# A change to a kernel

A Trainium2 kernel in Tile for eight cores. Each change is traced through the code before it is run; then its result is given, and at the end why.

## The inputs

From the reference program:

~~~python
D_MODEL = 1024
BATCH = 1
SEQ = 256
DEPTH = 2
N_HEADS = 16
N_KV_HEADS = 4
HEAD_DIM = D_MODEL // N_HEADS
KV_GROUP = N_HEADS // N_KV_HEADS
QKV_DIM = (N_HEADS + 2 * N_KV_HEADS) * HEAD_DIM
SCALE = HEAD_DIM ** -0.5
GRID_W = 64
ROPE_THETA = 10000.0
ROPE_AXIS_DIM = HEAD_DIM // 2
Q_BLOCK = 128
WINDOW = 128
N_MIXERS = 2
N_REL_BUCKETS = 32
REL_MAX_DIST = 128
N_GROUPS = 4
EXPERTS_PER_GROUP = 4
N_EXPERTS = N_GROUPS * EXPERTS_PER_GROUP
TOP_K_IN_GROUP = 2
D_EXPERT = D_MODEL // 2
NORM_EPS = 1e-6
NEG_INF = -1e30
kernel_name = 'hybrid_axial_window_gqa_hier_moe_encoder'
_drawn_inputs = setup_float32
def setup_float32(seed: int = 0) -> dict:
    key = jax.random.key(0)
    ks = jax.random.split(key, 16)
    f32 = jnp.float32
    nrm = lambda k, shape, scale: jax.random.normal(k, shape, f32) * scale
    return {
        'x': nrm(ks[0], (BATCH, SEQ, D_MODEL), 1.0),
        'ln_mix': 1.0 + nrm(ks[1], (DEPTH, D_MODEL), 0.02),
        'w_qkv': nrm(ks[2], (DEPTH, D_MODEL, QKV_DIM), D_MODEL ** -0.5),
        'q_norm': 1.0 + nrm(ks[3], (DEPTH, HEAD_DIM), 0.02),
        'k_norm': 1.0 + nrm(ks[4], (DEPTH, HEAD_DIM), 0.02),
        'w_o': nrm(ks[5], (DEPTH, N_HEADS * HEAD_DIM, D_MODEL), (N_HEADS * HEAD_DIM) ** -0.5),
        'rel_bias': nrm(ks[6], (N_HEADS, N_REL_BUCKETS), 0.5),
        'sinks': nrm(ks[7], (DEPTH // N_MIXERS, N_HEADS), 0.5),
        'ln_ffn': 1.0 + nrm(ks[8], (DEPTH, D_MODEL), 0.02),
        'w_group': nrm(ks[9], (DEPTH, D_MODEL, N_GROUPS), D_MODEL ** -0.5),
        'w_expert': nrm(ks[10], (DEPTH, D_MODEL, N_EXPERTS), D_MODEL ** -0.5),
        'w1': nrm(ks[11], (DEPTH, N_EXPERTS, D_MODEL, D_EXPERT), D_MODEL ** -0.5),
        'w3': nrm(ks[12], (DEPTH, N_EXPERTS, D_MODEL, D_EXPERT), D_MODEL ** -0.5),
        'w2': nrm(ks[13], (DEPTH, N_EXPERTS, D_EXPERT, D_MODEL), D_EXPERT ** -0.5),
    }
def setup_float32(seed=0):
    import zlib
    import numpy as np
    out = dict(_drawn_inputs(seed))
    spreads = {}
    factors = {'ln_mix': 8.0, 'q_norm': 3.485, 'k_norm': 8.0, 'sinks': 8.0}
    for name, (base, spread) in spreads.items():
        noise = np.random.default_rng([zlib.crc32(name.encode()), seed]).standard_normal(out[name].shape)
        drawn = base * np.exp(spread * noise) if base else spread * noise
        out[name] = __import__('jax').numpy.asarray(drawn.astype(out[name].dtype))
    for name, factor in factors.items():
        out[name] = (out[name] * factor).astype(out[name].dtype)
    return out
def setup_inputs():
    return {k: jnp.asarray(v).astype(jnp.bfloat16) for k, v in setup_float32(0).items()}
~~~

## The kernel

This version passes the check below. Parts that the changes do not touch are left out, as marked.

~~~python
import math
import numpy as np
import ml_dtypes
import concourse.bass as bass
from concourse import mybir
F32 = mybir.dt.float32
F16 = mybir.dt.float16
BF = mybir.dt.bfloat16
ACT = mybir.ActivationFunctionType
# ... lines 10 to 17 stand in the diff
    return {
        "x": (None, SHARD8, None),
        "rel_bias": (SHARD8, None),
        "sinks": (None, SHARD8),
        "w1": (None, SHARD8, None, None),
# ... lines 23 to 25 left out
def _t5_bucket(rel):
    nb, max_exact = 16, 8
    ret = np.where(rel > 0, nb, 0)
    n = np.abs(rel)
    large = max_exact + (
        np.log(np.maximum(n, 1).astype(np.float32) / np.float32(max_exact))
        / np.float32(math.log(128 / max_exact))
        * np.float32(nb - max_exact)
    ).astype(np.int32)
    large = np.minimum(large, nb - 1)
    return ret + np.where(n < max_exact, n, large)
def _constants():
    p = np.arange(128)
    ident = np.eye(128, dtype=np.float32)
    d = p % 64
    rot = (d // 32) * 32 + ((d % 32) + 16) % 32 + (p // 64) * 64
    rotm = np.zeros((128, 128), np.float32)
    rotm[rot, p] = 1.0
    block = (p[:, None] // 64 == p[None, :] // 64).astype(np.float32)
    pos = np.arange(256)
    row, col = pos // 64, pos % 64
    fr = 10000.0 ** (-(np.arange(16, dtype=np.float32) * 2.0 / 32.0))
    ar, ac = row[:, None] * fr[None], col[:, None] * fr[None]
    cos = np.concatenate([np.cos(ar), np.cos(ar), np.cos(ac), np.cos(ac)], 1).astype(np.float32).T
    sin = np.concatenate([-np.sin(ar), np.sin(ar), -np.sin(ac), np.sin(ac)], 1).astype(np.float32).T
    cos = np.concatenate([cos, cos], 0)
    sin = np.concatenate([sin, sin], 0)[rot]
    f32 = np.concatenate([cos, sin], 1)
    perm = np.zeros((128, 128), np.float32)
    T, jj, q = p // 64, (p // 16) % 4, p % 16
    perm[p, 32 * jj + 16 * T + q] = 1.0
    upper = (p[:, None] <= p[None, :]).astype(np.float32)
    iota = np.tile(np.arange(1, C + 1, dtype=np.float32), (128, 1))
    rel = np.arange(512) - 255
    onehot = np.zeros((33, 512), np.float32)
    bk = _t5_bucket(rel)
    for u in range(512):
        if abs(rel[u]) <= 128:
            onehot[bk[u], u] = 1.0
        else:
# ... lines 66 to 78 stand in the diff
    cf32, conehot, cb16 = _constants()
    d_f32 = nc.inline_tensor(cf32, name="k_f32")
    d_one = nc.inline_tensor(conehot, name="k_one")
    d_b16 = nc.inline_tensor(cb16, name="k_b16")
    d_tv = nc.dram_tensor("tv_scratch", [2, 512], BF)
    ET = mybir.EngineType
    with (
        tc.sbuf_pool(name="w", bufs=1) as wp,
        tc.sbuf_pool(name="k", bufs=1) as kp,
        tc.sbuf_pool(name="x", bufs=1) as xp,
# ... lines 89 to 91 left out
    ):
        def bank(dt=F32, n=512):
            return pp.tile([128, n], dt, name="bank", tag="bank")
        r_hi = xp.tile([128, 8, 256], BF, name="r_hi")
        r_lo = xp.tile([128, 8, 256], BF, name="r_lo")
# ... lines 97 to 109 stand in the diff
        nc.vector.memset(wz[:], 1.0)
        xrow = sp.tile([32, 1024], BF, name="xrow", tag="pt")
        nc.sync.dma_start(out=xrow[:], in_=ins["x"][0])
        nc.sync.dma_start(out=kb[:, 0:128], in_=d_b16[:, 0:128])
        nc.scalar.dma_start(out=gvec[0:16, :], in_=ins["ln_mix"][:, :].rearrange("i (k c) -> (i k) c", c=128))
        nc.scalar.dma_start(out=gvec[16:32, :], in_=ins["ln_ffn"][:, :].rearrange("i (k c) -> (i k) c", c=128))
        nc.scalar.dma_start(out=kb[:, 128:640], in_=d_b16[:, 128:640])
        nc.vector.memset(qvec[:], 0.0)
        for w, u, nm in ((0, 0, "q_norm"), (0, 1, "q_norm"), (1, 0, "k_norm")):
            nc.gpsimd.dma_start(out=qvec[2 * w : 2 * w + 2, 64 * u : 64 * u + 64], in_=ins[nm][:, :])
        nc.scalar.preload_act_table_set("natural_log_exp_and_others")
        idb, bcb, rotb, blockb = (kb[:, 128 * i : 128 * i + 128] for i in range(4))
        flipb = kb[:, 640:768]
        pid = nc.sync.partition_id()
        kvh = pid // 2
        wqkv = wp.tile([128, 8, 256], BF, name="wqkv")
        wo = wp.tile([128, 8, 1024], BF, name="wo")
        w1, w3, w2 = [], [], []
        for i in range(2):
            w1.append(wp.tile([128, 2, 8, 512], BF, name=f"w1{i}"))
            w3.append(wp.tile([128, 2, 8, 512], BF, name=f"w3{i}"))
            w2.append(wp.tile([128, 2, 4, 1024], BF, name=f"w2{i}"))
        def load_qkv(i):
            src = ins["w_qkv"][i].rearrange("(k p) c -> p k c", p=128)
            return [
                (wqkv[:, :, 0:128], src[:, :, bass.ds(pid * 128, 128)]),
                (wqkv[:, :, 128:192], src[:, :, bass.ds(kvh * 64 + 1024, 64)]),
                (wqkv[:, :, 192:256], src[:, :, bass.ds(kvh * 64 + 1280, 64)]),
            ]
        def load_wo(i):
            src = ins["w_o"][i].rearrange("(k p) c -> p k c", p=128)
            return [(wo[:, k, :], src[:, k, :]) for k in range(8)]
        def load_w13(i):
            ls = []
            for e in range(2):
                for wt, nm in ((w1, "w1"), (w3, "w3")):
                    src = ins[nm][i, e].rearrange("(k p) c -> p k c", p=128)
                    ls += [(wt[i][:, e, k : k + 2, :], src[:, k : k + 2, :]) for k in range(0, 8, 2)]
# ... lines 148 to 156 stand in the diff
            return ls
        def after(inst, dep, why):
            tc.add_manual_dep(
                inst.ins,
# ... lines 161 to 165 left out
        def stream(pieces, dep=None):
            for out, src in pieces:
                d = nc.sync.dma_start(out=out, in_=src)
                if dep is not None:
                    after(d, dep, "weights behind the exchange")
                    dep = None
                if len(in_flight) >= DEPTH:
                    after(d, in_flight[-DEPTH], "few weight loads in flight")
                in_flight.append(d)
# ... lines 175 to 181 stand in the diff
        rbt = kp.tile([33, 2], BF, name="rbt")
        oneh = kp.tile([33, 512], BF, name="oneh")
        rot32, block32, sel32 = km[:, 0:128], km[:, 128:256], km[:, 256:384]
        ident32 = km[:, 384:512]
        cosT, sinT = kf[:, 0:256], kf[:, 256:512]
        perm16, upper16 = kh[:, 0:128], kh[:, 128:256]
        iota16 = kh[:, 256 : 256 + C]
        ident16, ones16 = kh[:, 256 + C : 384 + C], kh[:, 384 + C : 512 + C]
        eps = kp.tile([128, 1], F32, name="eps")
        ones32 = kp.tile([128, 128], F32, name="ones32")
        onesb = kp.tile([1, 128], BF, name="onesb")
# ... lines 193 to 199 stand in the diff
        def warm(n, cols=512):
            for _ in range(n):
                nc.tensor.matmul(warm_ps[:, 0:cols], wz[:, 0:128], wz[:, 0:cols], start=True, stop=True)
        def constant_loads():
# ... lines 204 to 213 stand in the diff
                nc.gpsimd.dma_start(out=wrb[:, i, :, 4:20], in_=ins["w_expert"][i].rearrange("(k p) g -> p k g", p=128))
        def bias_loads():
            for i in range(1, 2):
                nc.gpsimd.dma_start(out=wrb[:, i, :, 0:4], in_=ins["w_group"][i].rearrange("(k p) g -> p k g", p=128))
                nc.gpsimd.dma_start(out=wrb[:, i, :, 4:20], in_=ins["w_expert"][i].rearrange("(k p) g -> p k g", p=128))
# ... lines 219 to 221 left out
            nc.gpsimd.dma_start(out=oneh[:], in_=d_one[:, :])
        def ffn_constants():
            gp = bank()
            nc.tensor.matmul(gp[:], bcb[0:4], grow[:].rearrange("j v c -> j (v c)"), start=True, stop=True)
# ... lines 226 to 235 stand in the diff
            skp = bank()
            nc.tensor.matmul(skp[:, 0:2], onesb[:], sinkb[:], start=True, stop=True)
            nc.scalar.copy(sink[:], skp[:, 0:2])
            nc.gpsimd.dma_start(out=d_tv[:, :], in_=tvs[:])
        def bias_tiles():
# ... lines 241 to 247 stand in the diff
            def send(out_ap, in_ap, **kw):
                s = next(sems)
                inc = cc.remote_dma_broadcast_einops(out_ap, in_ap, remote_sem=s, **kw)
                cc.wait_inc(s, inc, acquire=[out_ap])
            stream(load_qkv(0))
            nc.vector.memset(ones32[:], 1.0)
            nc.vector.memset(onesb[:], 1.0)
            nc.vector.memset(rbt[:], -1e30)
            nc.vector.memset(ones16, 1.0)
            xres = xin
            xT = None
            nc.gpsimd.tensor_copy(out=km[:, 0:384], in_=kb[:, 256:640])
            nc.gpsimd.tensor_copy(out=ident32, in_=idb)
            warm(W_START)
            xTp = bank(BF, 1024)
# ... lines 263 to 265 left out
            gTp = bank(BF, 1024)
            nc.tensor.transpose(gTp[:, 0:32], gvec[:], idb[0:32, 0:32])
            nc.scalar.copy(gT[:, 0:32], gTp[:, 0:32])
            def evacuate(n, dst, src):
                if n % 2:
                    nc.scalar.copy(dst, src)
                else:
                    nc.vector.tensor_copy(out=dst, in_=src)
            shp = lambda ap: ap.rearrange("p (b j t) -> p b j t", b=2, j=4)
            flat = lambda ap: ap.rearrange("p b j t -> p (b j t)")
            for L in range(2):
# ... lines 277 to 282 left out
                if L == 0:
                    xT = sp.tile([128, 2, 4, 32], F32, name="xT", bufs=2)
                    nc.scalar.copy(flat(xT[:]), xTp[:, 0:256])
                    nc.vector.tensor_mul(hhi[:], shp(xTp[:, 0:256]), gmix)
                else:
                    x2 = sp.tile([128, 2, 4, 32], F32, name="xT", bufs=2)
                    nc.vector.tensor_add(flat(x2[:]), flat(xT[:]), sT[:, 0:256])
                    xT = x2
                    nc.vector.tensor_mul(hhi[:], xT[:], gmix)
                send(r_hi[:], flat(hhi[:]), repeat="R p f -> S p R f")
                nc.vector.tensor_mul(h32[:], xT[:], gmix)
                nc.vector.tensor_sub(hlo[:], h32[:], hhi[:])
                send(r_lo[:], flat(hlo[:]), repeat="R p f -> S p R f")
                sqx = sp.tile([128, 8, 32], F32, name="sqx")
                nc.scalar.activation(sqx[:].rearrange("p k t -> p (k t)"), flat(xT[:]), ACT.Square)
                ssp = bank()
# ... lines 299 to 301 left out
                nc.scalar.copy(ssr[:], ssp[0:1, 0:32])
                send(r_ss[:], ssr[:], repeat="R p f -> S p R f")
                if L == 0:
                    constant_loads()
                    warm(W_QKV)
                    nc.tensor.transpose(gTp[:, 32:36], qvec[:], idb[0:4, 0:4])
                    nc.scalar.copy(gT[:, 32:36], gTp[:, 32:36])
                    nc.vector.tensor_scalar_mul(gT[:, 32:34], gT[:, 32:34], 0.125)
                else:
                    bias_tiles()
# ... lines 312 to 334 stand in the diff
                ssf = r_ss[:].rearrange("p r t -> p (r t)")
# ... lines 336 to 383 stand in the diff
                            nc.tensor.matmul(
# ... lines 385 to 408 stand in the diff
                            sc[hd][:, 256 * i : 256 * i + 256],
                            qt[64 * hd : 64 * hd + 64, 128 * i : 128 * i + 128],
                            kt[64 * hd : 64 * hd + 64, :],
                            start=L == 0,
                            stop=True,
# ... lines 414 to 426 stand in the diff
                    nc.vector.tensor_reduce(
                        nm[:, hs], sc[hd][:].rearrange("p (i k) -> p i k", i=2), axis=AX.X, op=ALU.max, negate=L == 0
# ... lines 429 to 489 stand in the diff
                        nc.tensor.matmul(nat[:, 0:256], perm16, r_y[:, r, :], start=r == 0, stop=r == 7)
                    x2 = sp.tile([128, 256], F32, name="xres", bufs=2)
                    nc.vector.tensor_add(x2[:], xres[:], nat[:, 0:256])
                    xres = x2
# ... lines 494 to 500 stand in the diff
                    for j in range(4):
                        mm = nc.tensor.matmul(
                            wn[32 * j : 32 * j + 32, 0:256],
                            r_o[:, r, :],
# ... lines 505 to 508 left out
                        first_o = first_o or mm
# ... lines 510 to 513 left out
                ss = sp.tile([128, 1], F32, name="ss")
                nc.scalar.activation(junk[:], xres[:], ACT.Square, accum_out=ss[:])
                xg32 = sp.tile([128, 256], F32, name="xg32")
                nc.vector.tensor_mul(xg32[:], xres[:], gln[:, L, :])
                warm(2)
                for cb in range(2):
                    nc.tensor.transpose(xtp[:, 128 * cb : 128 * cb + 128], xres[:, 128 * cb : 128 * cb + 128], ident32)
# ... lines 521 to 586 stand in the diff
                    pg = sp.tile([128, 2, 2, C], F16, name="pg", bufs=2)
                    pw = sp.tile([128, 2, 2, C], F16, name="pw", bufs=2)
                    te = lambda ap: ap.rearrange("p T e -> p (T e)").unsqueeze(2).to_broadcast([128, 4, C])
                    tes = lambda ap: ap.rearrange("p T e s -> p (T e) s")
                    nc.vector.tensor_tensor(
                        tes(pg[:]), iota16.unsqueeze(1).to_broadcast([128, 4, C]), te(psl[:]), op=ALU.is_equal
                    )
                    nc.gpsimd.tensor_mul(tes(pw[:]), tes(pg[:]), te(r_c[:]))
                    return pg, pw
                yall = sp.tile([128, 2, 1024], F16, name="yall")
                pg, pw = onehots()
                nc.vector.reduce_max(count[96:128, :], pps[96:128, 2:4], axis=AX.X)
                nc.vector.tensor_scalar(flag[96:128, :], count[96:128, :], C, None, op0=ALU.is_gt)
                xg = sp.tile([128, 8, 128], BF, name="xg")
                for b in range(4):
                    gp = bank()
                    for k in (2 * b, 2 * b + 1):
                        for T in range(2):
                            nc.tensor.matmul(
                                gp[:, 128 * (k % 2) : 128 * (k % 2) + 128],
                                r_h[:, 2 * (k // 2) + T, 128 * (k % 2) : 128 * (k % 2) + 128],
                                pg[:, T].rearrange("p e s -> p (e s)"),
                                start=T == 0,
                                stop=T == 1,
                            )
                    dst = xg[:, 2 * b : 2 * b + 2, :].rearrange("p b s -> p (b s)")
                    if b % 2:
                        nc.scalar.copy(dst, gp[:, 0:256])
                    else:
                        nc.vector.tensor_copy(out=dst, in_=gp[:, 0:256])
# ... lines 617 to 664 left out
                with tc.If(full > C):
# ... lines 666 to 675 left out
                    with tc.For_i(1, (full + (C - 1)) // C):
# ... lines 677 to 701 left out
                        with tc.For_i(0, 2) as e:
                            with tc.For_i(0, 4) as m:
# ... lines 704 to 715 left out
                                nc.vector.tensor_mul(
                                    hidr[:, bass.ds(4 * e + m, 1), :].rearrange("p o s -> p (o s)"), si[:, 0:C], h13[1][:, 0:C]
                                )
                        yr = sp.tile([128, 1024], F16, name="yr", tag="pe")
                        with tc.For_i(0, 4) as n:
                            for e in range(2):
                                yp = bank()
                                for m in range(4):
                                    nc.tensor.matmul(
                                        yp[0:C, 0:256],
                                        hidr[:, 4 * e + m, :],
                                        w2[L][:, e, m, bass.ds(256 * n, 256)],
# ... lines 728 to 730 left out
                                nc.vector.tensor_copy(out=yr[C * e : C * e + C, bass.ds(256 * n, 256)], in_=yp[0:C, 0:256])
                        for T in range(2):
                            for n in range(2):
                                zp = bank()
                                cs = slice(512 * n, 512 * n + 512)
                                nc.tensor.matmul(zp[:], pwtr[:, T], yr[:, cs], start=True, stop=True)
                                nc.vector.tensor_add(yall[:, T, cs], yall[:, T, cs], zp[:])
                    nc.scalar.preload_act_table_set("natural_log_exp_and_others")
                for T in range(2):
                    ys = sp.tile([128, 1024], F16, name="ys", bufs=2)
                    for n in range(2):
                        zp = bank()
                        src = yall[:, bass.ds(over, 1), 512 * n : 512 * n + 512] if T else yall[:, 0:1, 512 * n : 512 * n + 512]
                        nc.tensor.matmul(zp[:], pwt[:, T], src.rearrange("p o c -> p (o c)"), start=True, stop=True)
                        evacuate(n, ys[:, 512 * n : 512 * n + 512], zp[:])
# ... lines 746 to 752 stand in the diff
                        for r in range(8):
                            mm = nc.tensor.matmul(
                                sT[:, 128 * cb : 128 * cb + 128],
                                r_y[:, r, 128 * cb : 128 * cb + 128],
# ... lines 757 to 760 left out
                else:
                    xo = sp.tile([128, 256], BF, name="xo")
                    for u in range(2):
                        us = slice(64 * u, 64 * u + 64)
                        nat = bank()
                        for r in range(8):
                            nc.tensor.matmul(nat[us, 0:256], perm16[:, us], r_y[:, r, :], start=r == 0, stop=r == 7)
                        nc.vector.tensor_add(xo[us, :], xres[us, :], nat[us, 0:256])
                        send(r_out[us], xo[us, :], repeat="R p f -> S p R f")
            dst = outs[0][0].rearrange("(r t) (j c) -> j t r c", t=32, j=4)
            for j in range(4):
                (nc.scalar if j % 2 else nc.sync).dma_start(out=dst[j], in_=r_out[32 * j : 32 * j + 32])
~~~

## The check

Each version is built for the chip and then run in the instruction-level simulator with its race detector on. The run must end, and the outputs must be finite and agree with the reference within bounds. A version can fail by a data race, a semaphore race, a deadlock, NaN or inf, wrong values, a read of memory that it has not written, or a refusal by the build. The simulator fills memory that was never written with NaN and refuses most reads of bytes that still belong to an earlier tile. Tile gives a tile its slot at its first write; tiles of one tag take their slots in the order in which the code first writes them, while other ready work may be reordered; a deadlock over slots is found when the kernel is built.

## Change 1, to the kernel above

~~~diff
--- before.py
+++ after.py
@@ -10,8 +10,10 @@
 ALU = mybir.AluOpType
 AX = mybir.AxisListType
 GROUPS = [list(range(8))]
-W_START, W_QKV, W_QKV2, W_NORM, W_NORM2, W_SOFT, W_UNIT, W_WO, W_ROUTE, W_SLOT, W_SUM = 7, 4, 8, 1, 2, 3, 1, 5, 7, 3, 8
+W_START, W_QKV, W_QKV2, W_NORM, W_NORM2, W_SOFT, W_UNIT, W_WO, W_WO2, W_ROUTE, W_SLOT, W_SUM, W_SUM2 = 7, 4, 5, 1, 1, 3, 1, 5, 3, 6, 3, 7, 8
 DEPTH = 4
+A_END, B_END = 9, 14
+APART = 2.0**83
 C = 64
 SHARD8 = ("core_a", "core_b", "hbm")
 def input_shard_spec():
@@ -66,13 +68,9 @@
             onehot[32, u] = 1.0
     bc = np.zeros((128, 128), np.float32)
     bc[0:4] = (p // 32)[None, :] == np.arange(4)[:, None]
-    sk = np.zeros((128, 384), np.float32)
-    for n in range(4):
-        sk[n, 128 * (n % 2) : 128 * (n % 2) + 128] = 1.0
-        sk[n, 256 + 64 * (n // 2) : 320 + 64 * (n // 2)] = 1.0
     t32 = p % 32
     sel = (t32[:, None] == t32[None, :]).astype(np.float32)
-    b16 = np.concatenate([ident, bc, rotm, block, sel, ident[::-1], perm, upper, iota, sk], 1).astype(ml_dtypes.bfloat16)
+    b16 = np.concatenate([ident, bc, rotm, block, sel, ident[::-1], perm, upper, iota], 1).astype(ml_dtypes.bfloat16)
     return f32, onehot.astype(ml_dtypes.bfloat16), b16
 def kernel(tc, ins, outs):
     nc = tc.nc
@@ -97,13 +95,14 @@
         r_ss = xp.tile([1, 8, 32], F32, name="r_ss")
         r_o = xp.tile([128, 8, 32], F16, name="r_o")
         r_h = xp.tile([128, 8, 256], BF, name="r_h")
+        r_m = xp.tile([128, 2, 2], F16, name="r_m")
         r_c = xp.tile([128, 2, 2], F32, name="r_c")
         r_y = xp.tile([128, 8, 256], F16, name="r_y")
         r_out = xp.tile([128, 8, 256], BF, name="r_out")
-        shared = [b[:] for b in (r_hi, r_lo, r_ss, r_o, r_h, r_c, r_y, r_out)]
+        shared = [b[:] for b in (r_hi, r_lo, r_ss, r_o, r_h, r_m, r_c, r_y, r_out)]
         warm_ps = wps.tile([128, 512], F32, name="warm_ps")
         xin = kp.tile([128, 256], BF, name="xin")
-        kb = kp.tile([128, 8 * 128 + C + 384], BF, name="kb")
+        kb = kp.tile([128, 8 * 128 + C], BF, name="kb")
         gvec = kp.tile([32, 128], BF, name="gvec")
         qvec = kp.tile([4, 128], BF, name="qvec")
         wz = kp.tile([128, 512], BF, name="wz")
@@ -148,9 +147,9 @@
             return ls
         def load_w2(i):
             ls = []
-            for n in range(2):
-                for e in range(2):
-                    for m in (0, 2):
+            for m in (0, 2):
+                for n in range(2):
+                    for e in range(2):
                         src = ins["w2"][i, e].rearrange("(k p) c -> p k c", p=128)
                         cs = slice(512 * n, 512 * n + 512)
                         ls.append((w2[i][:, e, m : m + 2, cs], src[:, m : m + 2, cs]))
@@ -175,7 +174,6 @@
         kf = kp.tile([128, 512], F32, name="kf")
         km = kp.tile([128, 512], F32, name="km")
         kh = kp.tile([128, 4 * 128 + C], F16, name="kh")
-        skh = kp.tile([4, 384], F16, name="skh")
         grow = kp.tile([4, 2, 256], BF, name="grow")
         sinkb = kp.tile([1, 2], BF, name="sinkb")
         wrb = kp.tile([128, 2, 8, 20], BF, name="wrb")
@@ -193,7 +191,7 @@
         gT = kp.tile([128, 36], F32, name="gT")
         gln = kp.tile([128, 2, 256], F32, name="gln")
         sink = kp.tile([128, 2], F32, name="sink")
-        wr = kp.tile([128, 2, 8, 20], F32, name="wr")
+        wr = kp.tile([128, 2, 8, 24], F32, name="wr")
         tvs = kp.tile([2, 512], BF, name="tvs")
         biasm = kp.tile([128, 2, 384], BF, name="biasm")
         nc.vector.memset(eps[:], 1e-6)
@@ -204,10 +202,9 @@
             nc.gpsimd.dma_start(out=kf[:], in_=d_f32[:, :])
             for j in range(4):
                 nc.gpsimd.dma_start(out=xin[32 * j : 32 * j + 32, :], in_=ins["x"][0, :, 256 * j : 256 * j + 256])
-            nc.gpsimd.dma_start(out=kb[:, 640 : 1024 + C + 384], in_=d_b16[:, 640 : 1024 + C + 384])
+            nc.gpsimd.dma_start(out=kb[:, 640 : 1024 + C], in_=d_b16[:, 640 : 1024 + C])
             nc.gpsimd.tensor_copy(out=kh[:, 0 : 256 + C], in_=kb[:, 768 : 1024 + C])
             nc.gpsimd.tensor_copy(out=ident16, in_=idb)
-            nc.gpsimd.tensor_copy(out=skh[:], in_=kb[0:4, 1024 + C : 1024 + C + 384])
             nc.gpsimd.dma_start(out=grow[:], in_=ins["ln_ffn"][:, :].rearrange("i (j c) -> j i c", j=4))
             for i in range(1):
                 nc.gpsimd.dma_start(out=wrb[:, i, :, 0:4], in_=ins["w_group"][i].rearrange("(k p) g -> p k g", p=128))
@@ -226,10 +223,12 @@
             nc.scalar.copy(gln[:].rearrange("p v c -> p (v c)"), gp[:])
             for i in range(1):
                 nc.gpsimd.tensor_mul(
-                    wr[:, i], wrb[:, i], gT[:, 16 + 8 * i : 24 + 8 * i].unsqueeze(2).to_broadcast([128, 8, 20])
+                    wr[:, i, :, 0:20], wrb[:, i], gT[:, 16 + 8 * i : 24 + 8 * i].unsqueeze(2).to_broadcast([128, 8, 20])
                 )
+                nc.gpsimd.tensor_scalar(wr[:, i, :, 20:24], wr[:, i, :, 0:4], APART, None, op0=ALU.mult)
         def bias_constants():
-            nc.gpsimd.tensor_mul(wr[:, 1], wrb[:, 1], gT[:, 24:32].unsqueeze(2).to_broadcast([128, 8, 20]))
+            nc.gpsimd.tensor_mul(wr[:, 1, :, 0:20], wrb[:, 1], gT[:, 24:32].unsqueeze(2).to_broadcast([128, 8, 20]))
+            nc.gpsimd.tensor_scalar(wr[:, 1, :, 20:24], wr[:, 1, :, 0:4], APART, None, op0=ALU.mult)
             tvp = bank()
             nc.tensor.matmul(tvp[0:2, :], rbt[:], oneh[:], start=True, stop=True)
             nc.scalar.copy(tvs[:], tvp[0:2, :])
@@ -241,7 +240,7 @@
             src = bass.AP(tensor=d_tv[:, :].tensor, offset=0, ap=[[1, 128], [512, 2], [1, 384]])
             nc.gpsimd.dma_start(out=biasm[:], in_=src)
         with (
-            tc.collective(replica_groups=GROUPS, shared_outs=shared, sems=18) as cc,
+            tc.collective(replica_groups=GROUPS, shared_outs=shared, sems=20) as cc,
             tc.manual_schedule(engines={ET.PE, ET.Activation, ET.DVE, ET.SP, ET.Pool}),
         ):
             sems = iter(cc.sems)
@@ -312,23 +311,23 @@
                     warm(W_QKV2)
                 qp, kvp = bank(), bank()
                 first_hi = None
-                def project(pi, out, cols):
+                def project(pi, out, cols, ks=range(8)):
                     part = (r_hi, r_lo)[pi]
                     hv = part[:].rearrange("p r (b j t) -> p b j r t", b=2, j=4)
-                    for k in range(8):
+                    first = None
+                    for k in ks:
                         mm = nc.tensor.matmul(
                             out[:, 0:256], wqkv[:, k, cols], hv[:, k % 2, k // 2], start=pi == 0 and k == 0, stop=pi == 1 and k == 7
                         )
-                    return mm
+                        first = first or mm
+                    return first
                 qcols, kvcols = slice(0, 128), slice(128, 256)
-                first_hi = project(0, qp, qcols)
-                project(0, kvp, kvcols)
-                project(1, qp, qcols)
+                first_hi = project(0, kvp, kvcols)
+                project(0, qp, qcols)
                 if L == 0:
-                    stream(load_wo(0) + load_w13(0)[:12], first_hi)
+                    stream(load_wo(0) + load_w13(0)[:A_END], first_hi)
                 else:
-                    late = load_wo(1)[2:] + load_w13(1) + load_w2(1)
-                    stream(late[:17], first_hi)
+                    stream(load_wo(1) + load_w13(1)[: A_END - 1], first_hi)
                 er = sp.tile([1, 256], F32, name="er")
                 erh = sp.tile([1, 256], BF, name="erh")
                 erl = sp.tile([1, 256], BF, name="erl")
@@ -336,48 +335,69 @@
                 nc.vector.tensor_scalar(er[:], ssf, 1e-6 / 16, 64e-12, op0=ALU.mult, op1=ALU.add)
                 nc.vector.tensor_copy(out=erh[:], in_=er[:])
                 nc.vector.tensor_sub(erl[:], er[:], erh[:])
-                s2q, rvp = bank(), bank()
-                parts = (slice(0, 128), slice(0, 64))
-                s2s = [b_[p, 0:256] for b_, p in zip((s2q, rvp), parts)]
-                raws = [raw[p, 0:256] for raw, p in zip((qp, kvp), parts)]
-                gcols = [gT[p, 32 + 2 * b + L : 33 + 2 * b + L] for b, p in enumerate(parts)]
+                s2q, s2k, rvp = bank(), bank(), bank()
                 for i in range(2):
                     nc.tensor.matmul(
                         rvp[:, 256 + i : 257 + i], ssf[:, 128 * i : 128 * i + 128], ones32[0:1, 0:1], start=True, stop=True
                     )
-                for b, p in enumerate(parts):
-                    nc.tensor.matmul(s2s[b], onesb[:, p], erh[:], start=True, stop=False)
-                    nc.tensor.matmul(s2s[b], onesb[:, p], erl[:], start=False, stop=False)
-                sqs, us = [], []
                 tl = lambda nm, p: sp.tile([128, 256], F32, name=nm, bufs=2)[p, :]
-                for b, p in enumerate(parts):
-                    sq = tl("sq", p)
-                    nc.scalar.activation(sq, raws[b], ACT.Square)
-                    sqs.append(sq)
-                    if b == 0:
-                        project(1, kvp, kvcols)
-                    if L == 0:
-                        t1, t2 = tl("t1", p), tl("t2", p)
-                        nc.vector.scalar_tensor_tensor(t2, raws[b], gcols[b], sinT[p, :], op0=ALU.mult, op1=ALU.mult)
-                        nc.vector.scalar_tensor_tensor(t1, raws[b], gcols[b], cosT[p, :], op0=ALU.mult, op1=ALU.mult)
-                        us.append((t1, t2))
+                class Norm:
+                    def __init__(self, b):
+                        self.p = p = (slice(0, 128), slice(0, 64))[b]
+                        self.raw, self.s2 = (qp, kvp)[b][p, 0:256], (s2q, s2k)[b][p, 0:256]
+                        self.g = gT[p, 32 + 2 * b + L : 33 + 2 * b + L]
+                    def eps(self):
+                        nc.tensor.matmul(self.s2, onesb[:, self.p], erh[:], start=True, stop=False)
+                        nc.tensor.matmul(self.s2, onesb[:, self.p], erl[:], start=False, stop=False)
+                    def square(self):
+                        p = self.p
+                        self.sq = tl("sq", p)
+                        nc.scalar.activation(self.sq, self.raw, ACT.Square)
+                        if L == 0:
+                            self.t1, self.t2 = tl("t1", p), tl("t2", p)
+                            nc.vector.scalar_tensor_tensor(self.t2, self.raw, self.g, sinT[p, :], op0=ALU.mult, op1=ALU.mult)
+                            nc.vector.scalar_tensor_tensor(self.t1, self.raw, self.g, cosT[p, :], op0=ALU.mult, op1=ALU.mult)
+                    def sums(self):
+                        p = self.p
+                        nc.tensor.matmul(self.s2, block32[p, p], self.sq, start=False, stop=True)
+                        ln, self.rn = tl("ln", p), tl("rn", p)
+                        nc.scalar.activation(ln, self.s2, ACT.Ln, scale=1.0 / 64)
+                        nc.scalar.activation(self.rn, ln, ACT.Exp, scale=-0.5)
+                    def rope(self):
+                        if L == 0:
+                            p = self.p
+                            ro = bank()[p, 0:256]
+                            nc.tensor.matmul(ro, rot32[p, p], self.t2, start=True, stop=True)
+                            self.u = tl("u", p)
+                            nc.vector.tensor_add(self.u, self.t1, ro)
+                    def write(self, dst):
+                        if L == 0:
+                            nc.vector.tensor_mul(dst, self.u, self.rn)
+                        else:
+                            nc.vector.scalar_tensor_tensor(dst, self.raw, self.g, self.rn, op0=ALU.mult, op1=ALU.mult)
+                qn, kn = Norm(0), Norm(1)
+                qt = sp.tile([128, 256], F32, name="qt")
+                kt = sp.tile([128, 256], F32, name="kt")
                 vs = sp.tile([128, 256], F32, name="vs")
+                rv = sp.tile([128, 2], F32, name="rv")
+                vt = sp.tile([128, 2, 64], F16, name="vt")
+                kn.eps()
+                qn.eps()
+                project(1, kvp, kvcols)
+                kn.square()
                 nc.vector.tensor_copy(out=vs[64:128, :], in_=kvp[64:128, 0:256])
-                rns = []
-                for b, p in enumerate(parts):
-                    if L == 0:
-                        rp = bank()
-                        ro = rp[p, 0:256]
-                        nc.tensor.matmul(ro, rot32[p, p], us[b][1], start=True, stop=True)
-                        u = tl("u", p)
-                        nc.vector.tensor_add(u, us[b][0], ro)
-                        us[b] = u
-                    nc.tensor.matmul(s2s[b], block32[p, p], sqs[b], start=False, stop=True)
-                    ln, rn = tl("ln", p), tl("rn", p)
-                    nc.scalar.activation(ln, s2s[b], ACT.Ln, scale=1.0 / 64)
-                    nc.scalar.activation(rn, ln, ACT.Exp, scale=-0.5)
-                    rns.append(rn)
-                sc = [bank() for _ in range(2)]
+                project(1, qp, qcols, range(4))
+                kn.sums()
+                project(1, qp, qcols, range(4, 8))
+                kn.rope()
+                qn.square()
+                nc.scalar.activation(rv[:], rvp[:, 256:258], ACT.Ln, bias=eps[:], scale=1.0 / 1024)
+                nc.scalar.activation(rv[:], rv[:], ACT.Exp, scale=-0.5)
+                for i in range(2):
+                    nc.tensor.transpose(
+                        rvp[:, 384 + 64 * i : 448 + 64 * i], vs[64:128, 128 * i : 128 * i + 128], ident32[64:128, 64:128]
+                    )
+                sc = [bank() for _ in range(2)] if L == 1 else None
                 if L == 1:
                     for hd in range(2):
                         for i in range(2):
@@ -385,24 +405,16 @@
                                 sc[hd][:, 256 * i : 256 * i + 256], flipb, biasm[:, hd, 128 * (1 - i) : 128 * (1 - i) + 256],
                                 start=i == 0, stop=False, skip_group_check=True,
                             )
-                rv = sp.tile([128, 2], F32, name="rv")
-                vt = sp.tile([128, 2, 64], F16, name="vt")
-                nc.scalar.activation(rv[:], rvp[:, 256:258], ACT.Ln, bias=eps[:], scale=1.0 / 1024)
-                nc.scalar.activation(rv[:], rv[:], ACT.Exp, scale=-0.5)
-                for i in range(2):
-                    nc.tensor.transpose(
-                        rvp[:, 384 + 64 * i : 448 + 64 * i], vs[64:128, 128 * i : 128 * i + 128], ident32[64:128, 64:128]
-                    )
+                kn.write(kt[0:64, :])
+                kn.write(kt[64:128, :])
+                qn.sums()
+                qn.rope()
                 for i in range(2):
                     nc.scalar.activation(vt[:, i, :], rvp[:, 384 + 64 * i : 448 + 64 * i], ACT.Copy, scale=rv[:, i : i + 1])
+                if L == 0:
+                    sc = [bank() for _ in range(2)]
                 warm(W_NORM if L == 0 else W_NORM2)
-                qt = sp.tile([128, 256], F32, name="qt")
-                kt = sp.tile([128, 256], F32, name="kt")
-                for dst, b in ((qt[:], 0), (kt[0:64, :], 1), (kt[64:128, :], 1)):
-                    if L == 0:
-                        nc.vector.tensor_mul(dst, us[b], rns[b])
-                    else:
-                        nc.vector.scalar_tensor_tensor(dst, raws[b], gcols[b], rns[b], op0=ALU.mult, op1=ALU.mult)
+                qn.write(qt[:])
                 for i in range(2):
                     for hd in range(2):
                         nc.tensor.matmul(
@@ -414,13 +426,14 @@
                             skip_group_check=L == 1,
                         )
                 nm = sp.tile([128, 4], F32, name="nm")
-                es = sp.tile([128, 4], F16, name="es")
+                es = sp.tile([128, 4], F32, name="es")
+                den = sp.tile([128, 4], F32, name="den")
                 pe = sp.tile([128, 4, 256], F16, name="pe")
+                dg = sp.tile([128, 4, 128], F16, name="dg")
                 pt = sp.tile([128, 2, 2, 2, 128], F16, name="pt")
-                op, dp = bank(), bank()
                 ot = sp.tile([128, 8, 32], F16, name="ot")
-                rd = sp.tile([128, 256], F32, name="rd")
-                ptps = [bank(F16, 1024) for _ in range(2)]
+                ptps = [bank() for _ in range(2)]
+                op = bank()
                 warm(W_SOFT)
                 for hd in range(2):
                     hs = slice(2 * hd, 2 * hd + 2)
@@ -429,61 +442,53 @@
                     )
                     if L == 1:
                         nc.vector.tensor_scalar(nm[:, hs], nm[:, hs], sink[:, hd : hd + 1], -1.0, op0=ALU.max, op1=ALU.mult)
-                    for i in range(2):
-                        n = 2 * hd + i
-                        nc.scalar.activation(
-                            pe[:, n, :], sc[hd][:, 256 * i : 256 * i + 256], ACT.Exp, bias=nm[:, n : n + 1]
-                        )
+                if L == 1:
+                    nc.vector.tensor_add(
+                        es[:].rearrange("p (h i) -> p h i", h=2),
+                        nm[:].rearrange("p (h i) -> p h i", h=2),
+                        sink[:].unsqueeze(2).to_broadcast([128, 2, 2]),
+                    )
+                for n in range(4):
+                    hd, i = n // 2, n % 2
+                    if L == 1 and n == 3:
+                        nc.scalar.activation(es[:], es[:], ACT.Exp)
+                    nc.scalar.activation(
+                        pe[:, n, :], sc[hd][:, 256 * i : 256 * i + 256], ACT.Exp, bias=nm[:, n : n + 1], accum_out=den[:, n : n + 1]
+                    )
+                for ns in (slice(0, 3), slice(3, 4)) if L == 1 else (slice(0, 2), slice(2, 3), slice(3, 4)):
+                    if L == 1:
+                        nc.vector.tensor_add(den[:, ns], den[:, ns], es[:, ns])
+                    nc.vector.reciprocal(den[:, ns], den[:, ns])
+                    for n in range(4)[ns]:
+                        hd, i = n // 2, n % 2
+                        nc.vector.tensor_scalar(dg[:, n, :], ident16, den[:, n : n + 1], None, op0=ALU.mult)
                         for b in range(2):
-                            nc.tensor.transpose(
+                            nc.tensor.matmul(
                                 ptps[hd][:, 256 * b + 128 * i : 256 * b + 128 * i + 128],
                                 pe[:, n, 128 * b : 128 * b + 128],
-                                ident16,
+                                dg[:, n, :],
+                                start=True,
+                                stop=True,
                             )
                         warm(W_UNIT)
-                    if L == 1:
-                        nc.scalar.activation(es[:, hs], nm[:, hs], ACT.Exp, bias=sink[:, hd : hd + 1])
-                if L == 1:
-                    esp = bank(F16, 1024)
-                    nc.tensor.transpose(esp[0:4, 0:128], es[:], ident16)
                 for hd in range(2):
                     for b in range(2):
                         dst = pt[:, b, hd].rearrange("p i q -> p (i q)")
-                        if b and hd:
+                        if b:
                             nc.scalar.copy(dst, ptps[hd][:, 256 * b : 256 * b + 256])
                         else:
                             nc.vector.tensor_copy(out=dst, in_=ptps[hd][:, 256 * b : 256 * b + 256])
-                if L == 1:
-                    est = sp.tile([4, 256], F16, name="est")
-                    nc.vector.tensor_mul(
-                        est[:].rearrange("p (i q) -> p i q", i=2),
-                        esp[0:4, 0:128].unsqueeze(1).to_broadcast([4, 2, 128]),
-                        skh[:, 0:256].rearrange("p (i q) -> p i q", i=2),
-                    )
-                for out, lhs in ((dp, lambda b: ones16[:, 0:64]), (op, lambda b: vt[:, b, :])):
-                    for hd in range(2):
-                        hs = slice(64 * hd, 64 * hd + 64)
-                        for b in range(2):
-                            nc.tensor.matmul(
-                                out[hs, 0:256],
-                                lhs(b),
-                                pt[:, b, hd].rearrange("p i q -> p (i q)"),
-                                start=b == 0,
-                                stop=b == 1 and (L == 0 or out is op),
-                            )
-                    if out is dp and L == 1:
-                        for hd in range(2):
-                            hs = slice(64 * hd, 64 * hd + 64)
-                            nc.tensor.matmul(
-                                dp[hs, 0:256], skh[:, 256 + 64 * hd : 320 + 64 * hd], est[:], start=False, stop=True
-                            )
-                nc.scalar.activation(rd[:], dp[:, 0:256], ACT.Ln)
-                nc.scalar.activation(rd[:], rd[:], ACT.Exp, scale=-1.0)
-                ot_i = nc.vector.tensor_mul(ot[:].rearrange("p s t -> p (s t)"), op[:, 0:256], rd[:])
-                if L == 0:
-                    stream(load_w13(0)[12:], ot_i)
-                else:
-                    stream(late[17:21], ot_i)
+                for hd in range(2):
+                    for b in range(2):
+                        nc.tensor.matmul(
+                            op[64 * hd : 64 * hd + 64, 0:256],
+                            vt[:, b, :],
+                            pt[:, b, hd].rearrange("p i q -> p (i q)"),
+                            start=b == 0,
+                            stop=b == 1,
+                        )
+                ot_i = nc.scalar.copy(ot[:].rearrange("p s t -> p (s t)"), op[:, 0:256])
+                stream(load_w13(L)[A_END - L : B_END - L], ot_i)
                 if L == 1:
                     nat = bank()
                     for r in range(8):
@@ -494,7 +499,7 @@
                 send(r_o[:], ot[:], rearrange="R p S f -> S p R f")
                 if L == 0:
                     ffn_constants()
-                warm(W_WO)
+                warm(W_WO if L == 0 else W_WO2)
                 wn, xtp = bank(), bank()
                 first_o = None
                 for r in range(8):
@@ -521,66 +526,64 @@
                 warm(1)
                 xT = sp.tile([128, 2, 4, 32], F32, name="xT", bufs=2)
                 nc.vector.tensor_copy(out=flat(xT[:]), in_=xtp[:, 0:256])
-                lp = bank()
-                nc.tensor.matmul(lp[:, 20:21], sel32, ss[:], start=True, stop=True)
+                lp, sp1 = bank(), bank()
+                nc.tensor.matmul(sp1[:, 0:1], sel32, ss[:], start=True, stop=True)
                 rs = sp.tile([128, 1], F32, name="rs")
-                nc.scalar.activation(rs[:], lp[:, 20:21], ACT.Ln, bias=eps[:], scale=1.0 / 1024)
+                nc.scalar.activation(rs[:], sp1[:, 0:1], ACT.Ln, bias=eps[:], scale=1.0 / 1024)
                 nc.scalar.activation(rs[:], rs[:], ACT.Exp, scale=-0.5)
                 hb = sp.tile([128, 256], BF, name="hb")
-                nc.scalar.activation(hb[:], xg32[:], ACT.Copy, scale=rs[:])
+                nc.scalar.activation(hb[:, 0:128], xg32[:, 0:128], ACT.Copy, scale=rs[:])
+                nc.vector.tensor_scalar(hb[:, 128:256], xg32[:, 128:256], rs[:], None, op0=ALU.mult)
                 send(r_h[:], hb[:], repeat="R (j T q) c -> S (R q) (j T) c", sizes=dict(j=4, T=2))
                 for k in range(8):
-                    nc.tensor.matmul(lp[0:32, 0:20], xT[:, k % 2, k // 2, :], wr[:, L, k, :], start=k == 0, stop=k == 7)
+                    nc.tensor.matmul(lp[0:32, 0:24], xT[:, k % 2, k // 2, :], wr[:, L, k, :], start=k == 0, stop=k == 7)
                 warm(W_ROUTE)
                 cw = sp.tile([32, 8, 2], F32, name="cw")
+                cm = sp.tile([32, 8, 2], F16, name="cm")
+                el = sp.tile([32, 16], F32, name="el")
+                nc.scalar.copy(el[:], lp[0:32, 4:20])
                 gm = sp.tile([32, 1], F32, name="gm")
-                nc.vector.reduce_max(gm[:], lp[0:32, 0:4], axis=AX.X)
-                d4 = sp.tile([32, 4], F32, name="d4")
-                nc.vector.tensor_scalar(d4[:], lp[0:32, 0:4], gm[:], None, op0=ALU.subtract)
+                nc.vector.reduce_max(gm[:], lp[0:32, 20:24], axis=AX.X)
                 em = sp.tile([32, 4, 4], F32, name="em")
                 emf = em[:].rearrange("p g e -> p (g e)")
                 nc.vector.scalar_tensor_tensor(
                     em[:],
-                    d4[:].unsqueeze(2).to_broadcast([32, 4, 4]),
-                    1e25,
-                    lp[0:32, 4:20].rearrange("p (g e) -> p g e", g=4),
-                    op0=ALU.mult,
+                    lp[0:32, 20:24].unsqueeze(2).to_broadcast([32, 4, 4]),
+                    gm[:],
+                    el[:].rearrange("p (g e) -> p g e", g=4),
+                    op0=ALU.subtract,
                     op1=ALU.add,
                 )
+                m8 = sp.tile([32, 8], F32, name="m8")
+                nc.vector.max(m8[:], emf)
+                cm_i = nc.vector.tensor_scalar(cm[:], emf.rearrange("p (s e) -> p s e", s=8), m8[:, 1:2], None, op0=ALU.is_ge)
+                send(r_m[:], cm[:], rearrange="R (T q) S f -> S (R q) T f", sizes=dict(T=2))
+                d16 = sp.tile([32, 16], F32, name="d16")
+                nc.vector.tensor_scalar(d16[:], emf, m8[:, 0:1], None, op0=ALU.subtract)
+                d4 = sp.tile([32, 4], F32, name="d4")
+                nc.vector.tensor_scalar(d4[:], lp[0:32, 20:24], gm[:], 1.0 / APART, op0=ALU.subtract, op1=ALU.mult)
+                ex = sp.tile([32, 16], F32, name="ex")
+                nc.scalar.activation(ex[:], d16[:], ACT.Exp, scale=rs[0:32])
                 ge = sp.tile([32, 4], F32, name="ge")
                 gs = sp.tile([32, 1], F32, name="gs")
                 nc.scalar.activation(ge[:], d4[:], ACT.Exp, scale=rs[0:32], accum_out=gs[:])
-                m8 = sp.tile([32, 8], F32, name="m8")
-                nc.vector.max(m8[:], emf)
-                d16 = sp.tile([32, 16], F32, name="d16")
-                nc.vector.tensor_scalar(d16[:], emf, m8[:, 0:1], None, op0=ALU.subtract)
-                ex = sp.tile([32, 16], F32, name="ex")
-                nc.scalar.activation(ex[:], d16[:], ACT.Exp, scale=rs[0:32])
                 nc.scalar.preload_act_table_set("silu_and_others")
-                rgs = sp.tile([32, 1], F32, name="rgs")
-                nc.vector.reciprocal(rgs[:], gs[:])
                 ws = sp.tile([32, 16], F32, name="ws")
                 dn = sp.tile([32, 1], F32, name="dn")
                 nc.vector.scalar_tensor_tensor(
                     ws[:], emf, m8[:, 1:2], ex[:], op0=ALU.is_ge, op1=ALU.mult, accum_out=dn[:]
                 )
+                nc.vector.tensor_mul(dn[:], dn[:], gs[:])
                 nc.vector.reciprocal(dn[:], dn[:])
-                cw_i = nc.vector.tensor_scalar(
-                    cw[:], ws[:].rearrange("p (s e) -> p s e", s=8), dn[:], rgs[:], op0=ALU.mult, op1=ALU.mult
-                )
+                nc.vector.tensor_scalar(cw[:], ws[:].rearrange("p (s e) -> p s e", s=8), dn[:], None, op0=ALU.mult)
                 send(r_c[:], cw[:], rearrange="R (T q) S f -> S (R q) T f", sizes=dict(T=2))
-                mk = sp.tile([128, 2, 2], F16, name="mk")
-                nc.vector.tensor_scalar(mk[:], r_c[:], 0.0, None, op0=ALU.is_gt)
                 pps = bank()
-                nc.tensor.matmul(pps[:, 0:4], upper16, mk[:].rearrange("p T e -> p (T e)"), start=True, stop=False)
-                mm_c = nc.tensor.matmul(pps[:, 2:4], ones16, mk[:, 0, :], start=False, stop=True)
-                if L == 0:
-                    stream(load_w2(0) + load_qkv(1) + load_wo(1)[:2], cw_i)
-                else:
-                    stream(late[21:], cw_i)
+                nc.tensor.matmul(pps[:, 0:4], upper16, r_m[:].rearrange("p T e -> p (T e)"), start=True, stop=False)
+                mm_c = nc.tensor.matmul(pps[:, 2:4], ones16, r_m[:, 0, :], start=False, stop=True)
+                stream(load_w13(L)[B_END - L :] + load_w2(L) + (load_qkv(1) if L == 0 else []), cm_i)
                 warm(W_SLOT)
                 psl = sp.tile([128, 2, 2], F16, name="psl")
-                nc.vector.tensor_mul(psl[:], pps[:, 0:4].rearrange("p (T e) -> p T e", T=2), mk[:])
+                nc.vector.tensor_mul(psl[:], pps[:, 0:4].rearrange("p (T e) -> p T e", T=2), r_m[:])
                 count = sp.tile([128, 1], mybir.dt.int32, name="count")
                 flag = sp.tile([128, 1], mybir.dt.int32, name="flag")
                 def onehots():
@@ -746,7 +749,7 @@
                     send(r_y[64 * T : 64 * T + 64], ys[:], rearrange="R (S q) (j c) -> S (j q) R c", sizes=dict(j=4))
                 if L == 0:
                     bias_constants()
-                warm(W_SUM)
+                warm(W_SUM if L == 0 else W_SUM2)
                 if L == 0:
                     sT = bank()
                     for cb in range(2):
~~~

### Trace

1. Hunks in order.
   - Warm constants, `A_END, B_END`, `APART`: Python numbers.
   - `_constants`: `sk` dropped from `b16`.
   - `r_m` [128,2,2] F16 is added to `shared`; `kb` narrows.
   - `load_w2` reorders; `skh` goes; `wr` widens from 20 to 24.
   - `constant_loads`, `ffn_constants`, `bias_constants`: narrower load, new columns 20:24.
   - Collective: `sems` 18 to 20.
   - Projection and norm: `kvp` goes first, class `Norm`, separate bank `s2k`, later `sc` when L is 0.
   - Softmax: `den`, `dg`, scaled matmul transposes; `dp`, `esp`, `est`, `rd` go.
   - Routing: `sp1`, `el`, `cm`, send of `r_m`, new stream splits.
   - Sum: `W_SUM2`.

2. Do the constants unpack and slice correctly? There are 13 names and 13 values. `b16` holds ident, bc, rotm, block, sel, flip, perm, upper = 8*128, plus C = 64, so 1088 columns. `kb` is `8 * 128 + C` = 1088, and the load `640 : 1024 + C` ends at 1088. The `kh` copy takes 768:1088, which is 320 = 256 + C. `skh` was used only in the removed denominator code among printed lines. These sizes agree.

3. Are all weights still loaded? `load_w13` makes 2*2*4 = 16 pieces. L=0: `[:9]`, `[9:14]`, `[14:]`. L=1: `[:8]`, `[8:13]`, `[13:]`. Each layer covers 0..15. `load_wo(1)` is now streamed whole in L=1 after `first_hi`, and its readers come later, after the `r_o` send. `load_w2(L)` covers m, n, e, 8 pieces. `load_qkv(1)` is streamed in L=0 behind `cm_i`, after every `project` of that layer. Each dependency (`first_hi`, `ot_i`, `cm_i`) is created earlier in the code than the DMA behind it, so SP waits backwards only.

4. Semaphores: sends per layer are `r_hi`, `r_lo`, `r_ss`, `r_o`, `r_h`, `r_m`, `r_c`, and two of `r_y`, so 9. Two layers give 18, and two `r_out` sends give 20. `sems=20` matches, and each send takes its own semaphore.

5. Can a peer's L=1 write to `r_m` reach a core still reading it in L=0? Readers are the two `pps` matmuls and `nc.vector.tensor_mul(psl[:], ... r_m[:])`. `psl` feeds `pg`, which feeds `pw` and the expert output, which feeds `ys`, which feeds `send(r_y...)`. A peer's L=1 `cm` needs `sT`, whose matmuls read all eight slots of `r_y`. The L=1 send is thus ordered behind every L=0 reader. For `r_c` the one reader printed is the Pool multiply into `pw`, on the same chain through `pwt` (its making is in left-out lines). First reads of `r_m` follow `cc.wait_inc(s, inc, acquire=[out_ap])`. The shapes match: `cm` 32 = T2*q16, S8, f2; `r_m` 128 = R8*q16, T2, f2.

6. Projection accumulation. `project(0, kvp)` starts at pi 0, k 0; `project(1, kvp)` stops at k 7. For `qp`, `range(4)` runs k 0..3 without start or stop, and `range(4, 8)` ends with stop at k 7. `kn.square()` reads `kvp` after both parts, and `qn.square()` comes after the second half of `qp`. `s2k` opens in `kn.eps()`, closes in `kn.sums()`, and has its own bank, so no start elsewhere clears its bits. `s2q` is the same with `qn`. The Trainium skill's PSUM page says `first_mm` clears the whole bank over the quadrants written; `rvp` holds only complete single matmuls and transposes, so clearing there costs nothing.

7. Names inside `Norm`: method `eps` lives in class scope, so `bias=eps[:]` still means the tile. `L`, `erh`, `gT`, `tl` resolve by closure. In L=0, `self.u`, `t1`, `t2` are set before use; in L=1 `write` uses `raw`. `tl` tags have `bufs=2`, with k then q once per layer: two tiles, two slots.

8. Do the banks deadlock? The pool's count stands in left-out lines. L=1 first-write order: `kvp`, `qp`, `rvp`, `s2k`, `s2q`, `sc0`, `sc1`. `raw` keeps `kvp` and `qp` alive past the bias matmuls. `s2k` has its last read in the Ln of `kn.sums()`, ahead of the `sc` writes. So six must be held at once: `kvp`, `qp`, `rvp`, `s2q`, `sc0`, `sc1`. The earlier version also held six there: `qp`, `kvp`, `s2q`, `rvp`, two `sc`. That Ln waits on a PE matmul issued before the bias matmuls, so no cycle. L=0: `kvp` is freed after `vs` and t1/t2, `qp` after `qn.square`, each `ro` after its add; `sc` is written only after `qn.write`. The softmax part holds `sc` two, `ptps` two, `op`: fewer than before. Routing adds only `sp1`, read by one Ln. No shortage shows.

9. Softmax. `accum_out=den[:, n : n + 1]` is F32 and the row's sum. In L=1, column 2*hd+i of `es` is `nm` + `sink[hd]`, exponentiated on ScalarE before n=3. DVE first adds columns 0:3, then 3:4, all after their writers. `dg` = ident16 times 1/den. The matmul gives out[k,q] = pe[q,k]/den[q], the same layout the transpose gave. In `ptps` F32 512 columns, ranges 256*b+128*i reach 512; each is a single start/stop matmul, so bit clearing harms none. Largest denominators are near 257, so 1/den is near 0.0039, normal in F16. `op` then needs no further division. ScalarE and VectorE both read one `ptps` bank; Tile serializes same-bank access.

10. Is `APART` safe? 2^83 is about 9.7e24; group logits times it stay far below 3e38, and power-of-two scaling is exact. `em` = (lp20:24 − gm) + el: 0 + el in the winning group, hugely negative elsewhere. The instruction has one PSUM tensor, `lp`, with `el` and `gm` in SBUF, as the PSUM page requires at most one PSUM input. `d4` multiplies by 2^-83, a normal fp32 value. `exp` of about −1e20 or lower gives 0, and none is inf or NaN.

11. Who writes `wr` 20:24 before use? Pool's `tensor_scalar` follows its own multiply into 0:20, both layers, in SBUF; `ffn_constants` precedes L=0 routing and `bias_constants` precedes L=1. The `lp` matmul takes 24 columns, all written.

12. `cm` = emf ≥ second maximum, the same test as in `ws`, so slots and weights agree; chosen entries have positive weight as before. `cw` = ws/(dn*gs) equals the former product of reciprocals. `gs` comes from ScalarE's `ge` before the silu preload, with both exps still ahead of it. The split of `hb` covers 0:128 and 128:256 on two engines before its send.

13. SBUF: `dg` adds 1 KiB per partition and `wr` 256 bytes; `rd`, `est`, `skh` and 384 columns of `kb` leave, so the total does not visibly grow.

14. Weighing: no fault was met. The riskiest new access is the remote write of `r_m`, closed by `acquire=[out_ap]` and by the chain from `psl` to `send(r_y...)`. What remains is the unseen bank count and unseen uses of removed names. The forecast is that the version should pass.

Verdict before the run: it passes the check (chance of passing: 84 in 100).

### Result

The version passed the check.

## Why change 1 passed

A near version was refused by the build:

~~~text
AssertionError: scalar_tensor_tensor: in0 and in1 cannot both be in PSUM; an instruction reads at most one non-scalar input from PSUM (copy one to SBUF first)
~~~

From that version to this one:

~~~diff
--- before.py
+++ after.py
@@ -541,4 +541,6 @@
                 cw = sp.tile([32, 8, 2], F32, name="cw")
                 cm = sp.tile([32, 8, 2], F16, name="cm")
+                el = sp.tile([32, 16], F32, name="el")
+                nc.scalar.copy(el[:], lp[0:32, 4:20])
                 gm = sp.tile([32, 1], F32, name="gm")
                 nc.vector.reduce_max(gm[:], lp[0:32, 20:24], axis=AX.X)
@@ -549,5 +551,5 @@
                     lp[0:32, 20:24].unsqueeze(2).to_broadcast([32, 4, 4]),
                     gm[:],
-                    lp[0:32, 4:20].rearrange("p (g e) -> p g e", g=4),
+                    el[:].rearrange("p (g e) -> p g e", g=4),
                     op0=ALU.subtract,
                     op1=ALU.add,
~~~

The change was easiest to break at the `scalar_tensor_tensor` that builds `em`. In the original kernel its `in0` was `d4`, an SBUF tile, so `lp[0:32, 4:20]` was the only PSUM tensor. The new code feeds the `APART`-scaled logits straight from `lp[0:32, 20:24]`, so the expert logits must not also come from PSUM. `nc.scalar.copy(el[:], lp[0:32, 4:20])` moves them to SBUF first, and `el[:]` is then `in1`; `gm[:]` is an SBUF scalar operand.

The near version differs only there: it passed `lp[0:32, 4:20]` as `in1`. The build's message, "in0 and in1 cannot both be in PSUM", names exactly that pair. The rule is in the message and in the Trainium skill's PSUM page: a VectorE instruction takes at most one tensor input from PSUM, pointer scalars not counted. That page adds that trn2 reads a second PSUM input as zeros with no error, so the near version would likely have added zeros in place of expert logits on a chip (not run).

The other new paths also hold: `sems=20` covers 9 sends per layer plus two of `r_out`, and `acquire=[out_ap]` makes this core's reads of `r_m` wait for the pushes.

The trace in hindsight. The forecast was right. Step 10 decided it: "one PSUM tensor, `lp`, with `el` and `gm` in SBUF" is the rule the near version broke. Step 14 ranked the `r_m` write as riskiest instead.

Step 8 is false in "The earlier version also held six there". There the Ln reads of `s2q` preceded the first `sc` write, so in code order only `qp`, `kvp`, `rvp` and two `sc` were still live: five. The new order has six live, because `qn.sums()` follows the bias matmuls. Its "six must be held at once" is too strict: the last reads of `kvp`, the two `kn.write` calls on VectorE, wait on no matmul behind the bias matmuls, so `kvp` can be freed before the `sc` writes. The slot count is in left-out lines; the passing build settles only that this order has no deadlock over slots.

Step 5 rested partly on left-out lines for the making of `pwt`.

To carry over. When a fused VectorE instruction has an SBUF tensor input replaced by a PSUM slice, check that its other tensor input is not in PSUM too; if it is, one of the two must be put in SBUF first, here by a copy. When reordering code around banks, recount the banks held at once in both versions.
